# A change to a kernel

A Trainium2 kernel in raw Bass. Each change is traced through the code before it is run; then its result is given, and at the end why.

## The inputs

From the reference program:

~~~python
D_MODEL = 1024
BATCH = 1
SEQ = 256
DEPTH = 2
N_EVEN = (DEPTH + 1) // 2
N_ODD = DEPTH // 2
MLA_HEADS = 8
MLA_Q_RANK = 384
MLA_KV_RANK = 256
MLA_NOPE = 64
MLA_ROPE = 32
MLA_V = 64
MLA_QK = MLA_NOPE + MLA_ROPE
Q_BLOCK = 128
RET_HEADS = 8
RET_DK = 64
RET_DV = 64
RET_CHUNK = 128
RET_DECAY_BASE = 5.0
GLA_HEADS = 4
GLA_DK = 128
GLA_DV = 256
GLA_GATE_RANK = 16
GLA_TAU = 16.0
GLA_CHUNK = 64
D_FF = 2816
CONV_W = 3
ROPE_THETA = 10000.0
EPS = 1e-6
EVEN_SPLIT = (MLA_Q_RANK, MLA_KV_RANK, MLA_ROPE,
              RET_HEADS * RET_DK, RET_HEADS * RET_DK, RET_HEADS * RET_DV, RET_HEADS * RET_DV)
EVEN_IN = MLA_Q_RANK + MLA_KV_RANK + MLA_ROPE + 2 * RET_HEADS * RET_DK + 2 * RET_HEADS * RET_DV
EVEN_OUT = MLA_HEADS * MLA_V + RET_HEADS * RET_DV
ODD_SPLIT = (GLA_HEADS * GLA_DK, GLA_HEADS * GLA_DK, GLA_HEADS * GLA_DV, GLA_HEADS * GLA_DV,
             GLA_GATE_RANK, GLA_GATE_RANK)
ODD_OUT = GLA_HEADS * GLA_DV
GRID_W = 64
CTX_LEN = 256
ATT_HEADS = 8
def setup_inputs(seed=0):
    out = dict(first_inputs(seed))
    for name, value in second_inputs(seed + 1).items():
        if name != "x":
            out[name + "_2"] = value
    return out
def setup_inputs(seed=0):
    import zlib
    import numpy as np
    out = dict(_drawn_inputs(seed))
    spreads = {}
    factors = {'mla_q_norm': 8.0,
     'mla_kv_norm': 8.0,
     'mla_q_head_norm': 8.0,
     'mla_k_head_norm': 8.0,
     'ret_out_norm': 4.107,
     'gla_b_gate_fwd': 3.365,
     'gla_b_gate_bwd': 3.527,
     'gla_out_norm': 3.943,
     'ffn_conv_b': 3.226,
     'norm1_g_2': 7.67,
     'norm2_g_2': 5.42,
     'conv_b_2': 64.0,
     'attn_sink_2': 8.0,
     'g_att_2': 8.0,
     'g_ml_2': 8.0,
     'b_router_2': 6.631,
     'final_g_2': 7.998}
    for name, (base, spread) in spreads.items():
        noise = np.random.default_rng([zlib.crc32(name.encode()), seed]).standard_normal(out[name].shape)
        drawn = base * np.exp(spread * noise) if base else spread * noise
        out[name] = jnp.asarray(drawn.astype(out[name].dtype))
    for name, factor in factors.items():
        out[name] = (out[name] * factor).astype(out[name].dtype)
    return out
~~~

## The kernel

This version passes the check below. Parts that the changes do not touch are left out, as marked.

~~~python
from collections import namedtuple
from contextlib import ExitStack
import numpy as np
import concourse.bass as bass
from concourse import mybir
from concourse.alu_op_type import AluOpType as ALU
ACT = mybir.ActivationFunctionType
AX = mybir.AxisListType
F32 = mybir.dt.float32
I32 = mybir.dt.int32
F32R = mybir.dt.float32r
BF16 = mybir.dt.bfloat16
P = 128
T = 256
TT = T // P
D = 1024
KD = D // P
# ... lines 18 to 21 left out
MH, MQK, MNOPE, MROPE, MV = 8, 96, 64, 32, 64
# ... lines 23 to 29 left out
CAP = 15.0
# ... lines 31 to 36 left out
COLS = {}
NCOLS = 0
for _name, _n in (("mix_even", 8), ("mix_odd", 8), ("ffn", 16), ("conv_w", 132), ("conv_b", 44), ("q_norm", 3),
                  ("kv_norm", 2), ("ret_g", 4), ("gla_g", 8), ("norm1", 16), ("norm2", 16), ("b_mod", 96),
                  ("conv_w2", 40), ("conv_b2", 8), ("g_att", 8), ("g_ml", 8), ("final", 8), ("cond", 16),
                  ("b_gates", 8), ("qh", 1), ("kh", 1)):
    COLS[_name] = NCOLS
    NCOLS += _n
ROWS = {}
NROWS = 0
for _name, _n in (("qh", 96), ("kh", 96), ("theta", 16), ("sink", 16), ("b_router", 8)):
    ROWS[_name] = NROWS
    NROWS += _n
CST = {}
# ... lines 51 to 56 left out
NKEEP = CST["relp"]
# ... lines 58 to 68 left out
def expert_pieces(x):
    up = [[Piece(w, (0, x), r * 512, (r + 1) * 512, j * NM, (j + 1) * NM) for w in ("exp_w1_2", "exp_w3_2")]
          for j in range(NP) for r in range(2)]
    return up + [Piece("exp_w2_2", (0, x), c * 256, (c + 1) * 256, 0, D) for c in range(KF // 2)]
# ... lines 73 to 79 stand in the diff
assert sum(FILL.values()) == MOD_PIECES
ONE = [(0, q) for q in range(4)]
NORM = {"even": ONE, "ffn0": ONE, "odd": ONE, "ffn1": ONE, "n1_0": [(1, q) for q in range(4)] + ONE,
        "n2_0": [(hf, q) for q in range(4) for hf in range(2)], "n1_1": ONE + [(1, q) for q in range(4)],
        "n2_1": ONE, "final": ONE}
ROUTED = 80
MIXED = {"even": 0, "odd": 2, "mix0": 4, "mix1": 8}
def constants():
# ... lines 88 to 107 left out
    ang = np.stack([(tok // 64).astype(np.float32)[:, None] * inv16, (tok % 64).astype(np.float32)[:, None] * inv16], 1)
    axial = np.stack([np.cos(ang), np.sin(ang)], 1)
# ... lines 110 to 127 left out
class Lane:
    def __init__(self, engine, sig, name):
        self.engine, self.sig, self.order, self.steps, self.told = engine, sig, sig(name), 0, {}
    def step(self, ins):
        ins.then_inc(self.order, 1)
        self.steps += 1
        self.engine.wait_ge(self.order, self.steps)
    def tell(self, ins, name):
        ins.then_inc(self.sig(name), 1)
        self.told[name] = self.told.get(name, 0) + 1
        self.engine.wait_ge(self.sig(name), self.told[name])
    def wait(self, name, n):
        self.engine.wait_ge(self.sig(name), n)
def build(nc, A, out):
    ctx = ExitStack()
    with ctx:
        def sb(name, shape, dt=F32):
            return ctx.enter_context(nc.sbuf_tensor(name, shape, dt))
        sems = {}
        def sig(name):
            if name not in sems:
                sems[name] = ctx.enter_context(nc.semaphore(name))
            return sems[name]
        def sb_twice(name, shape):
            at = -(-nc.sbuf_base // 32) * 32
            return sb(name, shape), nc.alloc_sbuf_tensor_at(name + "_r", shape, F32R, offset=at)
        ring, ring_lo = sb_twice("ring", [P, SLOTS, SLOT])
        ring_hi = sb("ring_hi", [P, HIS, SLOT], F32R)
        res = sb("res", [P, 2, KD, T])
# ... lines 157 to 160 left out
        temp = sb("temp", [P, 1024])
        cst = sb("cst", [P, NKEEP])
        cols = sb("cols", [P, NCOLS])
        rows = sb("rows", [P, NROWS])
        mods = sb("mods", [P, 2, 48, 2])
        stat = sb("stat", [P, 96])
        passes = sb("passes", [P, 2], I32)
        ps = ctx.enter_context(nc.psum_tensor("ps", [P, 8, 512], F32))
        def keep(name, n):
            return cst[:, CST[name]:CST[name] + n]
        def col(name, i):
            return cols[:, COLS[name] + i:COLS[name] + i + 1]
        ident, ones = keep("ident", P), keep("ones", P)
        rstds = areaA[:, 10368:10880]
        warm = sb("warm", [P, 1])
# ... lines 176 to 195 left out
        kr = area(temp, 512, TT, MROPE)
        qsq, ksq = area(areaB, 0, TT * MH, MQK), area(areaB, 2048, TT * MH, MNOPE)
        rT = area(spare, 0, 8, T)
        decay = area(extra_f, 0, RH, TT, T)
        sdec = area(areaB, 0, 2, 2, TT * T)
        roT, rsq = area(areaB, 2048, 2, T), area(areaB, 2560, 2, TT * 2, RD)
        ang = area(temp, 0, TT, 48)
# ... lines 203 to 209 stand in the diff
        la = area(areaA, 8256, 2, TT, 512)
        gaT = area(areaA, 10880, T)
        kdT = area(areaB, 0, 2, TT, 512)
        glam = area(areaB, 2048, 6, P)
# ... lines 214 to 249 left out
        before, slots = moe_const[:, 0:P], moe_const[:, P:2 * P]
        xexp = [area(extra, 2048 * i, 2, KD, P) for i in range(2)]
        msil = area(temp, 0, 2, NM)
        mprod = area(temp, 512, 2, NM)
        mturn = area(areaA, 10240, 2, NM)
        combine, taken, rank = (stat[:, 16 * i:16 * i + 16].rearrange("p (t e) -> p t e", t=TT) for i in range(3))
        modrow = area(res[:, 1, :, :].rearrange("p k t -> p (k t)"), 0, 2, 256)
        cond32 = area(res[:, 1, :, :].rearrange("p k t -> p (k t)"), 512, KD, 32)
# ... lines 258 to 268 left out
        first_split = {}
# ... lines 270 to 273 left out
        RET_AT = [5, 7, 9, 11]
# ... lines 275 to 285 left out
        def _(pe):
# ... lines 287 to 501 left out
            def attend_mla():
# ... lines 503 to 528 left out
                def turn_ret(t, g):
                    pe.wait_ge(sig("ret_rope"), g + 1)
                    u = take("ret_T", t, g, bank=2)
                    for j in range(4):
# ... lines 533 to 538 stand in the diff
                    if n + 2 < len(MLA):
                        scores(n + 2)
                    fill(1)
                    turn_p(n)
                    if n:
                        pv(n - 1)
                    if n in RET_AT:
                        turn_ret(*divmod(RET_AT.index(n), 2))
                pv(len(MLA) - 1)
            def attend_pairs(l):
# ... lines 549 to 593 left out
                for n in range(len(hv)):
                    turn_p(n)
                    if n + 2 < len(hv):
                        scores(n + 2)
                    if n >= 2 and n % 2 == 0:
                        pv(n // 2 - 1)
                    if n >= 2 and n % 2 == 1:
# ... lines 601 to 607 stand in the diff
                for m2 in range(2):
                    m = mm(ps[:, u.bank, 2 * m2:2 * m2 + 2], modrow[:, i % 2, m2 * P:(m2 + 1) * P], keep("modsel", 2))
                full(m, u)
            filled = [0]
            def fill(n):
                for i in range(filled[0], filled[0] + n):
                    l, c = divmod(i, MOD_PIECES // 2)
                    v = chunk(Piece("w_mod_2", l, 0, D, c * 256, (c + 1) * 256), SLOT, "p (k c) -> p k c", k=8)
                    u = take("mod", i, bank=7)
                    for half in range(2):
                        for strip in range(4):
                            k = 2 * strip + half
                            m = mm(ps[32 * strip:32 * strip + 32, u.bank, 0:256], cond32[:, k, :], v[:, k, :],
                                   half == 0, half == 1)
                    full(m, u)
                    release_with(u)
# ... lines 624 to 631 stand in the diff
            w = ("w_in_even", 0)
            tokens("even_in", w, 0, 0, 512)
            tokens("even_in", w, 1, 512, EVEN["rq"])
            tokens("even_in", w, 2, EVEN["rq"], EVEN["rk"])
            parts(2, 2, "even")
# ... lines 637 to 644 left out
            tokens("even_in", w, 3, EVEN["rk"], EVEN["rv"])
# ... lines 646 to 654 left out
            tokens("even_in", w, 4, EVEN["rv"], EVEN["rg"])
# ... lines 656 to 664 left out
            tokens("even_in", w, 5, EVEN["rg"], EVEN["end"])
# ... lines 666 to 674 left out
            def ret_scores(p):
                us = [take("ret_s", p, hd, bank=2 * (p % 2) + hd) for hd in range(2)]
                if p == 0:
                    keep_warm(us[0], 4)
                    pe.wait_ge(sig("ret_T"), 4)
                    parts(5, 5, "even")
# ... lines 681 to 1077 left out
                scatter(NE - 1).then_inc(sig("scattered"), 1)
            pe.wait_ge(sig("scattered"), n_passes * 1)
            for u in moe_acc:
                pe.sem_inc(bank_full[u.bank], 1)
# ... lines 1082 to 1091 stand in the diff
                    sp.wait_ge(*chunks[n - SLOTS][2])
                end = at + P * size_of(src)
                sp.dma_start(view, A["stream"][at:end].rearrange("(p n) -> p n", p=P)).then_inc(slot_full[n % SLOTS], 16)
                at = end
            GROUP = NE // 2 * CPE
            def load_expert(group, n):
                e, c = divmod(n, CPE)
                slot = moe["plan"][n][0]
                sp.dma_start(ring[:, slot, :], A["experts"][group * (NE // 2) + e, c, :, :]).then_inc(slot_full[slot], 16)
            def opened(i, n):
                sem, value, per = moe["plan"][n - SLOTS][2]
                sp.wait_ge(sem, i * (per // 2) + value)
                sp.sem_inc(sig("slot_open"), 1)
            for n in range(SLOTS):
                sp.wait_ge(*chunks[moe["chunk"] + n - SLOTS][2])
                load_expert(0, n)
            sp.wait_ge(sig("passes"), 1)
            last = sp.value_load(passes[0:1, 1:2], min_val=1, max_val=3)
            with sp.Fori(0, last) as i:
# ... lines 1111 to 1116 left out
            for i in range(4):
                sp.wait_ge(sig("out_ready"), i + 1)
                sp.dma_start(out[:, 2 * i:2 * i + 2, :], h[:, 0, 2 * i:2 * i + 2, :]).then_inc(sig("out_stored"), 16)
            sp.wait_ge(sig("out_stored"), 64)
# ... lines 1121 to 1127 stand in the diff
                    hf, k = divmod(i, KD)
                    pool.wait_ge(sig("h_hi"), rested[0] + i + 1)
                    pool.tensor_tensor(h_lo[:, hf, k, :], h[:, hf, k, :], h_hi[:, hf, k, :].bitcast(F32),
                                       ALU.subtract).then_inc(sig("h_lo"), 1)
                rested[0] += n * KD
            h_rest(1)
            pool.dma_start(areaA[:, 10560:11072], C[:, CST["relp"]:CST["relp"] + 512]).then_inc(sig("even_loaded"), 16)
            pool.dma_start(areaB[:, 7424:7936], C[:, CST["relm"]:CST["relm"] + 512]).then_inc(sig("even_loaded"), 16)
# ... lines 1136 to 1139 left out
            for d, x in enumerate(("fwd", "bwd")):
                pool.dma_start(wg[GR * d:GR * d + GR, d, :], A[f"gla_w_gate_{x}"][0]).then_inc(sig("gla_const"), 16)
                pool.dma_start(wg[2 * GR:2 * GR + 1, d, :], A[f"gla_b_gate_{x}"]).then_inc(sig("gla_const"), 16)
            def split_hidden(n, src, hi, lo):
# ... lines 1144 to 1146 left out
                pool.tensor_tensor(lo, src, hi.bitcast(F32), ALU.subtract).then_inc(sig("hidden_ready"), 1)
# ... lines 1148 to 1154 left out
            pool.dma_start(res[:, 1, :, :], A["ctxT"]).then_inc(sig("ctx_loaded"), 16)
# ... lines 1156 to 1171 left out
            with pool.Fori(0, n_passes) as i:
                for e in range(NE):
                    for j in range(NP):
# ... lines 1175 to 1180 left out
                        pool.tensor_tensor(lo, mturn[:, n % 2, :], hi.bitcast(F32),
                                           ALU.subtract).then_inc(sig("moe_hidden"), 1)
# ... lines 1183 to 1191 left out
        def evacuate(lane, copy, ahead, first, last, tag, c0, c1, tiles, mine, dst, name):
            for j, a in enumerate(range(c0, c1, 512)):
                b = min(a + 512, c1)
                ahead(min(first + 2 * j + 4, last))
                for t in tiles:
                    if t % 2 == mine:
                        u = look(lane.engine, tag, j, t)
                        ins = copy(dst(t, a - c0, b - c0), ps[:, u.bank, 0:b - a])
# ... lines 1200 to 1215 left out
        def _(act):
            L = Lane(act, sig, "act_step")
            def copy(dst, src):
                return act.activation(dst, src, ACT.Copy)
            added = [0]
            def squares(tag, a=0, b=None):
                steps = NORM[tag]
                for i in range(a, len(steps) if b is None else b):
                    hf, q = steps[i]
                    if tag == "even":
                        L.wait("x_loaded", 16)
                    elif tag == "n1_0" and hf == 1:
                        L.wait("ctx_loaded", 16)
                    else:
                        added[0] += 1
                        L.wait("res_part", added[0])
                    if i >= 2:
                        L.wait("square_used", squares.before + i - 1)
                    L.tell(act.activation(temp[:, 512 * (i % 2):512 * (i % 2) + 512],
                                          res[:, hf, 2 * q:2 * q + 2, :].rearrange("p a b -> p (a b)"), ACT.Square),
                           "square")
                    if i == len(steps) - 1:
                        squares.before += len(steps) - 1
            squares.before = 0
            def preload(function):
                L.step(act.activation(warm[:, :], ones[:, 0:1], function))
            def root(tag, a=0):
                squares(tag, a)
                u, n = look(act, "norm", tag), T * len({hf for hf, _ in NORM[tag]})
                free(L, act.activation(rstds[:, 0:n], ps[:, u.bank, 0:n], ACT.Sqrt, bias=eps, scale=1.0 / D), u,
                     "root_ready")
            def rstd(v, n):
                L.step(act.activation(v, v, ACT.Sqrt, bias=eps, scale=1.0 / n))
            def attend_mla():
                for n, (t, hd) in enumerate(MLA):
# ... lines 1251 to 1254 left out
                    free(L, act.activation(mla_p[:, n % 3, :], ps[:, u.bank, 0:T], ACT.Exp, bias=stat[:, n:n + 1],
                                           scale=MQK ** -0.5, accum_out=stat[:, 16 + n:17 + n]), u, "att_p")
                    fill(1)
                    if n % 2:
# ... lines 1259 to 1266 stand in the diff
            def attend_pairs(l):
                hv = halves(l)
                def copy_pT(n):
# ... lines 1270 to 1272 left out
                    free(L, copy(pair_pT[:, j % 2, 1, 0:hv[n].keys, (n % 2) * P:(n % 2 + 1) * P],
                                 ps[:, u.bank, 0:hv[n].keys * P].rearrange("p (k c) -> p k c", c=P)), u, "pair_pT_act")
                for n, w in enumerate(hv):
                    L.wait("pair_m", 16 * l + n + 1)
                    for hd in range(2):
# ... lines 1278 to 1280 left out
                        free(L, act.activation(pair_p[:, 2 * (n % 2) + hd, 0:w.keys * P], ps[:, u.bank, 0:w.keys * P],
                                               ACT.Exp, bias=pair_neg[:, i:i + 1], scale=AD ** -0.5,
# ... lines 1283 to 1290 left out
                    if n in (2, 3):
                        hi_upto(first_split[f"out{l}"] + n - 1)
                copy_pT(len(hv) - 1)
            def weights_hi(j):
# ... lines 1295 to 1299 left out
                L.tell(copy(ring_hi[:, j % HIS, 0:size], ring[:, n % SLOTS, 0:size]), "weights_hi")
            his, rounded = [0], [0]
            def hi_upto(n):
                while his[0] < n:
                    weights_hi(his[0])
                    his[0] += 1
            def h_rounded(n):
                for i in range(n * KD):
                    hf, k = divmod(i, KD)
                    L.wait("h_raw", rounded[0] + i + 1)
                    L.tell(copy(h_hi[:, hf, k, :], h[:, hf, k, :]), "h_hi")
                rounded[0] += n * KD
            def pairs_hi(tag, fps, gain):
                for fp in fps:
                    u = look(act, tag, "mixT", fp)
                    if gain(2 * fp) is None:
                        L.tell(copy(h_hi[:, 0, 2 * fp:2 * fp + 2, :],
                                    ps[:, u.bank, :].rearrange("p (a b) -> p a b", a=2)), "mixT_hi")
                        continue
                    for f in (2 * fp, 2 * fp + 1):
                        L.tell(act.activation(h_hi[:, 0, f, :], ps[:, u.bank, (f % 2) * T:(f % 2 + 1) * T], ACT.Copy,
                                              scale=gain(f)), "mixT_hi")
            def mixT_hi(tag, tiles, gain):
                for t in tiles:
                    for g in range(2):
                        u = look(act, tag, "mixT", t, g)
                        for j in range(4):
                            f = 4 * g + j
                            dst, src = h_hi[:, t // 2, f, (t % 2) * P:(t % 2 + 1) * P], ps[:, u.bank, j * P:(j + 1) * P]
                            scale = 1.0 if gain(f) is None else gain(f)
                            L.tell(act.activation(dst, src, ACT.Copy, scale=scale), "mixT_hi")
            filled = [0]
            def turned_mod(i):
                l, c = divmod(i, MOD_PIECES // 2)
                u = look(act, "modT", i)
                free(L, copy(mods[:, l, 2 * c:2 * c + 2, :], ps[:, u.bank, 0:4].rearrange("p (a b) -> p a b", a=2)), u)
            def fill(n):
                for i in range(filled[0], filled[0] + n):
                    u = look(act, "mod", i)
                    free(L, copy(modrow[:, i % 2, :], ps[:, u.bank, 0:256]), u, "mod_row")
# ... lines 1340 to 1361 stand in the diff
            hi_upto(j + 4)
            part_copy("even_in", pe_, 0, 0, 512)
            hi_upto(j + 6)
            part_copy("even_in", pe_, 1, 512, EVEN["rq"])
            L.wait("part_dve", PARTS["even_dve"] + 2)
            for t in range(TT):
                for i, (a, n) in enumerate(((0, CQ), (CQ, CKV), (EVEN["kr"], MROPE))):
                    L.step(act.activation(qsq[:, 0:4, :].rearrange("p a b -> p (a b)")[:, 0:n], pe_[:, t, a:a + n], ACT.Square,
# ... lines 1370 to 1373 left out
            hi_upto(j + 8)
            part_copy("even_in", pe_, 2, EVEN["rq"], EVEN["rk"])
            for g in range(3):
                u = look(act, "mla_cT", g)
                for f in range(2 * g, min(2 * g + 2, 5)):
                    gain = col("q_norm", f) if f < 3 else col("kv_norm", f - 3)
                    ins = act.activation(cT[:, f, :], ps[:, u.bank, (f % 2) * T:(f % 2 + 1) * T], ACT.Copy, scale=gain)
                    if f == min(2 * g + 1, 4):
                        free(L, ins, u, "mla_cT")
                    else:
                        L.step(ins)
            hi_upto(j + 10)
            part_copy("even_in", pe_, 3, EVEN["rk"], EVEN["rv"])
            L.wait("latent_scale", 1)
            for half in range(2):
                for t in range(TT):
                    u = look(act, "mla_q", t, half)
                    dst = qh[:, t, 4 * half:4 * half + 4, :].rearrange("p a b -> p (a b)")
                    free(L, act.activation(dst, ps[:, u.bank, 0:384], ACT.Copy, scale=stat[:, t:t + 1]), u)
            L.tell(act.activation(qsq, qh.rearrange("p t h d -> p (t h) d"), ACT.Square), "heads_sq")
            hi_upto(j + 11)
# ... lines 1395 to 1397 left out
            hi_upto(j + 12)
            part_copy("even_in", pe_, 4, EVEN["rv"], EVEN["rg"])
            for half in range(2):
                for t in range(TT):
                    u = look(act, "mla_kv", t, half)
                    dst = kv[:, t, 4 * half:4 * half + 4, :].rearrange("p a b -> p (a b)")
                    free(L, act.activation(dst, ps[:, u.bank, :], ACT.Copy, scale=stat[:, 2 + t:3 + t]), u)
# ... lines 1405 to 1408 left out
            preload(ACT.Silu)
            for t in range(TT):
                u = look(act, "even_in", 5, t)
                free(L, act.activation(pe_[:, t, EVEN["rg"]:EVEN["end"]], ps[:, u.bank, :], ACT.Silu), u, "part_act")
            act.sem_inc(sig("proj_act"), 1)
            preload(ACT.Exp)
            for t in range(TT):
                for g in range(2):
                    u = look(act, "mla", "qT", t, g)
                    free(L, act.activation(qT[0:MQK, 4 * g:4 * g + 4, t * P:(t + 1) * P],
                                           ps[0:MQK, u.bank, :].rearrange("p (a b) -> p a b", a=4), ACT.Copy,
                                           scale=col("qh", 0)[0:MQK, :]), u, "mla_qT")
            attend_mla()
            preload(ACT.Sqrt)
            def ret_oT(p):
                u = look(act, "ret_o", p)
                free(L, copy(roT[:, p % 2, :], ps[:, u.bank, 0:T]), u, "ret_oT")
# ... lines 1426 to 1562 left out
            for l in range(2):
# ... lines 1564 to 1571 left out
                for g in range(4):
                    ins = act.activation(gates[0:4, g, :], ps[32 * g:32 * g + 4, u.bank, :], ACT.Tanh,
                                         bias=cols[0:4, COLS["b_gates"] + 4 * l + g:COLS["b_gates"] + 4 * l + g + 1],
                                         scale=1.0 / CAP)
# ... lines 1576 to 1682 left out
            def expert_hi(i, n):
# ... lines 1684 to 1687 left out
                copy(ring_hi[:, (moe["split"] + n) % HIS, :], ring[:, s, :]).then_inc(sig("weights_hi"), 1)
            def expert_out(e):
                act.activation(yexp[0], ps[:, 2:4, :].rearrange("p a b -> p (a b)"), ACT.Copy,
                               scale=wcur[:, e % 2:e % 2 + 1]).then_inc(sig("yexp_hi"), 1)
# ... lines 1692 to 1727 left out
        def _(dve):
            L = Lane(dve, sig, "dve_step")
            S, TTN, TS, STT = L.step, dve.tensor_tensor, dve.tensor_scalar, dve.scalar_tensor_tensor
            def copy(dst, src):
                return dve.tensor_copy(dst, src)
# ... lines 1733 to 1735 left out
            def norm(n, gain, shift=None, name="h_ready", split=False):
                norms[0] += 1
                rs = rstds[:, 0:n * T]
                L.wait("root_ready", norms[0])
                S(dve.reciprocal(rs, rs))
                for i in range(n * KD):
                    hf, k = divmod(i, KD)
                    if shift:
                        if k % 4 == 0:
                            S(TTN(h[:, hf, k:k + 4, :], res[:, hf, k:k + 4, :],
                                  bc(rs[:, hf * T:(hf + 1) * T], 1, [P, 4, T]), ALU.mult))
                        ins = TS(h[:, hf, k, :], h[:, hf, k, :], gain(hf, k), shift(hf, k), ALU.mult, ALU.add)
                    else:
                        ins = STT(out=h[:, hf, k, :], in0=res[:, hf, k, :], scalar=gain(hf, k),
                                  in1=rs[:, hf * T:(hf + 1) * T], op0=ALU.mult, op1=ALU.mult)
                    if split:
                        L.tell(ins, "h_raw")
                    else:
                        S(ins)
                    if name == "out_ready" and k % 2:
                        dve.sem_inc(sig(name), 1)
                if name != "out_ready":
                    dve.sem_inc(sig(name), 1)
# ... lines 1759 to 1767 left out
            def lo_upto(n):
                while los[0] < n:
                    weights_lo(los[0])
                    los[0] += 1
# ... lines 1772 to 1809 left out
            def attend_pairs(l):
# ... lines 1811 to 1824 left out
                def copy_pT(n):
# ... lines 1826 to 1828 left out
                    free(L, copy(pair_pT[:, j % 2, 0, 0:hv[n].keys, (n % 2) * P:(n % 2 + 1) * P],
                                 ps[:, u.bank, 0:hv[n].keys * P].rearrange("p (k c) -> p k c", c=P)), u, "pair_pT_dve")
                def heads(j):
                    u = look(dve, "pair", l, "o", j)
                    free(L, copy(pair_oT[:, j % 2, :], ps[:, u.bank, 0:T]), u, "pair_oT")
                    sl = slice(4 * j, 4 * j + 4)
                    L.wait("pair_esink", 8 * l + j + 1)
                    S(TTN(pair_den[:, sl], pair_den[:, sl], pair_sink[:, sl], ALU.add))
# ... lines 1837 to 1848 left out
                for n in range(len(hv)):
# ... lines 1850 to 1856 left out
                    if n in (3, 5):
                        lo_upto(first_split[f"out{l}"] + n // 2)
                heads(len(hv) // 2 - 1)
                output(len(hv) // 2 - 1)
            def pairs_lo(tag, fps, gain):
                for fp in fps:
                    u = look(dve, tag, "mixT", fp)
                    if gain(2 * fp) is None:
                        turned[0] += 1
                        L.wait("mixT_hi", turned[0])
                        free(L, TTN(h_lo[:, 0, 2 * fp:2 * fp + 2, :], ps[:, u.bank, :].rearrange("p (a b) -> p a b", a=2),
                                    h_hi[:, 0, 2 * fp:2 * fp + 2, :].bitcast(F32), ALU.subtract), u, "mixT_ready")
# ... lines 1869 to 1871 left out
                    for f in (2 * fp, 2 * fp + 1):
                        ins = STT(out=h_lo[:, 0, f, :], in0=ps[:, u.bank, (f % 2) * T:(f % 2 + 1) * T], scalar=gain(f),
                                  in1=h_hi[:, 0, f, :].bitcast(F32), op0=ALU.mult, op1=ALU.subtract)
# ... lines 1875 to 1878 left out
            def mixT(tag, tiles, gain):
                for t in tiles:
                    for g in range(2):
                        u = look(dve, tag, "mixT", t, g)
                        for j in range(4):
# ... lines 1884 to 1889 left out
                            if gain(f) is None:
                                ins = TTN(h_lo[at], src, hi, ALU.subtract)
                            else:
                                ins = STT(out=h_lo[at], in0=src, scalar=gain(f), in1=hi, op0=ALU.mult,
                                          op1=ALU.subtract)
                            if j < 3:
                                S(ins)
# ... lines 1897 to 1921 stand in the diff
            TWO_PI = 2 * np.pi
            c1 = 6.28125
            c2 = 0.0019350051879882812
            c3 = float(TWO_PI - c1 - c2)
            magic = 1.5 * 2.0 ** 23
            S(TS(angn, ang, float(1 / TWO_PI), None, ALU.mult))
            S(TS(angn, angn, magic, None, ALU.add))
            S(TS(angn, angn, -magic, None, ALU.add))
# ... lines 1930 to 1945 stand in the diff
            def ret_rope(a):
                x = pe_[:, :, a:a + 512].rearrange("p t (h d) -> p t h d", d=RD)
                x1, x2 = x[:, :, :, 0:32], x[:, :, :, 32:64]
                c, s = (bc(w[:, :, 16:48], 2, [P, TT, RH, 32]) for w in (cos, sin))
# ... lines 1950 to 1952 left out
            lo_upto(j + 4)
            part_copy("even_in", pe_, 0, 0, 512)
            lo_upto(j + 6)
            part_copy("even_in", pe_, 1, 512, EVEN["rq"])
# ... lines 1957 to 1959 left out
            small = [area(temp, 576 + 32 * i, TT, 16) for i in range(2)]
            rope(x[:, :, 0:16], x[:, :, 16:32], kr[:, :, 0:16], kr[:, :, 16:32], turns[:, 4], turns[:, 5], small[0], small[1],
                 turns[:, 6], turns[:, 7])
            lo_upto(j + 8)
            part_copy("even_in", pe_, 2, EVEN["rq"], EVEN["rk"])
            L.wait("part_act", PARTS["even_act"] + 3)
            ret_rope(EVEN["rq"])
            lo_upto(j + 10)
            part_copy("even_in", pe_, 3, EVEN["rk"], EVEN["rv"])
# ... lines 1969 to 1971 left out
            S(dve.tensor_reduce(stat[:, 16:32], qsq, AX.X, ALU.add))
            dve.sem_inc(sig("heads_sumsq"), 1)
            lo_upto(j + 11)
# ... lines 1975 to 1979 left out
            t1, t2 = (area(temp, 256 * i, TT, MH, 16) for i in range(2))
            rope(x1, x2, x1, x2, w[0], w[1], t1, t2, w[2], w[3])
            dve.sem_inc(sig("mla_heads"), 1)
            lo_upto(j + 12)
            part_copy("even_in", pe_, 4, EVEN["rv"], EVEN["rg"])
            L.wait("heads_sq", 2)
            S(dve.tensor_reduce(stat[:, 32:48], ksq, AX.X, ALU.add))
            v = stat[:, 32:48].rearrange("p (t h) -> p t h", t=TT)
            S(TTN(v, v, bc(stat[:, 4:6], 2, [P, TT, MH]), ALU.add))
# ... lines 1989 to 1995 left out
            for t in range(TT):
                for g in range(2):
                    u = look(dve, "mla", "kT", t, g)
                    free(L, TS(kT[0:MQK, 4 * g:4 * g + 4, t * P:(t + 1) * P],
                               ps[0:MQK, u.bank, :].rearrange("p (a b) -> p a b", a=4), col("kh", 0)[0:MQK, :], None,
                               ALU.mult), u, "mla_kT")
            L.wait("even_loaded", 48)
            attend_mla()
            L.wait("part_act", PARTS["even_act"] + 7)
            for n in range(6):
                if n < 4:
                    for hd in range(2):
                        u = look(dve, "ret_s", n, hd)
# ... lines 2009 to 2011 left out
                        free(L, STT(out=sdec[:, n % 2, hd, :], in0=ps[:, u.bank, :], scalar=RD ** -0.5,
                                    in1=decay[:, 2 * n + hd, :, :].rearrange("p a b -> p (a b)"), op0=ALU.mult,
                                    op1=ALU.mult), u, "ret_sdec")
                if n == 3:
                    pairs_lo("even", (0, 1), lambda f: None)
                if 1 <= n <= 4:
# ... lines 2018 to 2020 left out
                    S(dve.tensor_reduce(stat[:, 4 * p:4 * p + 4], rsq[:, p % 2, :, :], AX.X, ALU.add))
                    dve.sem_inc(sig("heads_sumsq"), 1)
                    if n == 4:
                        lo_upto(first_split["even_out"] + 1)
# ... lines 2025 to 2033 left out
            pairs_lo("even", (2, 3), lambda f: col("ret_g", f - 4))
            def add_out(tag, after):
                for m in range(KD):
                    lo_upto(first_split[tag] + min(m // 2 + 3, 4))
                    if m == KD - 2:
                        lo_upto(first_split[after] + 1)
                    u = look(dve, tag, m)
                    free(L, TTN(res[:, 0, m, :], ps[:, u.bank, 0:T], res[:, 0, m, :], ALU.add), u,
                         "res_part" if m % 2 else None)
                dve.sem_inc(sig("residual"), 1)
            add_out("even_out", "ffn0")
            def modulations():
                L.wait("mod_done", 1)
                bm = cols[:, COLS["b_mod"]:COLS["b_mod"] + 96]
                m = mods[:, :, :, :].rearrange("p l c x -> p (l c) x")
                S(TTN(m, m, bc(bm, 2, [P, 96, 2]), ALU.add))
                for l in range(2):
                    for j, name in ((1, "norm1"), (4, "norm2")):
                        g = cols[:, COLS[name] + 8 * l:COLS[name] + 8 * l + 8]
                        m = mods[:, l, 8 * j:8 * j + 8, :]
                        S(STT(out=m, in0=m, scalar=1.0, in1=bc(g, 2, [P, 8, 2]), op0=ALU.add, op1=ALU.mult))
            def ffn1(l):
                j = first_split[f"ffn{l}"]
                norm(1, lambda hf, k: col("ffn", 8 * l + k), split=True)
                lo_upto(j + 2)
# ... lines 2059 to 2065 left out
                for m in range(KF):
                    u = look(dve, f"ffn{l}", "up", m)
                    x, y = ps[:, u.bank, 0:T], fconv[:, m % 2, 0:T]
                    w = [col("conv_w", (3 * l + i) * KF + m) for i in range(3)]
                    S(TS(y, x, w[1], col("conv_b", KF * l + m), ALU.mult, ALU.add))
                    S(STT(out=y[:, 1:T], in0=x[:, 0:T - 1], scalar=w[0], in1=y[:, 1:T], op0=ALU.mult, op1=ALU.add))
                    L.tell(STT(out=y[:, 0:T - 1], in0=x[:, 1:T], scalar=w[2], in1=y[:, 0:T - 1],
                               op0=ALU.mult, op1=ALU.add), "conv1")
# ... lines 2074 to 2408 left out
            def gathered_share(dst, bank):
                copy(wcur[:, dst:dst + 1], ps[:, bank, T:T + 1]).then_inc(sig("wcur"), 1)
                copy(put_back[:, dst, :], ps[:, bank, 0:T]).then_inc(sig("wcur"), 1)
# ... lines 2412 to 2414 left out
            def expert_lo(i, n):
                s, j = moe["plan"][n][0], moe["split"] + n
                dve.wait_ge(sig("weights_hi"), i * (NE * CPE) + (j + 1))
                TTN(ring_lo[:, s, :], ring[:, s, :], ring_hi[:, j % HIS, :].bitcast(F32),
                    ALU.subtract).then_inc(sig("weights_lo"), 1)
            def expert_out(e):
                STT(out=yexp[1], in0=ps[:, 2:4, :].rearrange("p a b -> p (a b)"), scalar=wcur[:, e % 2:e % 2 + 1],
                    in1=yexp[0].bitcast(F32), op0=ALU.mult, op1=ALU.subtract).then_inc(sig("yexp"), 1)
            n_passes = dve.value_load(passes[0:1, 0:1], min_val=1, max_val=2)
            with dve.Fori(0, n_passes) as i:
# ... lines 2425 to 2431 left out
                for e in range(NE):
# ... lines 2433 to 2436 left out
                    if e == NE - 1:
                        r_ = rank.rearrange("p t e -> p (t e)")
                        TS(r_, r_, -float(P), None, ALU.add).then_inc(sig("rank"), 1)
# ... lines 2440 to 2476 left out
STREAMED = ["w_in_even", "mla_w_uq", "mla_w_ukv", "w_out_even", "w_in_odd", "w_out_odd", "ffn_w_up", "ffn_w_down",
            "w_mod_2", "w_in_2", "w_out_2", "ffn_w1_2", "ffn_w3_2", "ffn_w2_2", "w_router_2"]
SMALL = ["gla_w_gate_fwd", "gla_b_gate_fwd", "gla_w_gate_bwd", "gla_b_gate_bwd"]
def kernel(**inputs):
# ... lines 2481 to 2484 left out
    I = {k: _np.asarray(v) for k, v in inputs.items()}
# ... lines 2486 to 2490 left out
    bg = _np.zeros((P, 8), _np.float32)
# ... lines 2492 to 2499 left out
    rows = [I["mla_q_head_norm"], I["mla_k_head_norm"], I["ret_theta_fwd"], I["ret_theta_bwd"], I["attn_sink_2"],
# ... lines 2501 to 2511 left out
    A, feed = {}, {}
    for name, a in arrays.items():
        feed[f"in_{name}"] = a
        A[name] = nc.dram_tensor(f"in_{name}", a.shape, _mybir.dt.from_np(a.dtype), kind="ExternalInput").ap()
    out = nc.dram_tensor("out_xT", (P, KD, T), F32, kind="ExternalOutput").ap()
    A["stream"] = nc.dram_tensor("in_stream", (sum(I[w].size for w in STREAMED) + 2 * D * (P - 16),), F32, kind="ExternalInput").ap()
# ... lines 2518 to 2521 left out
~~~

## The check

Each version is built for the chip and then run in the instruction-level simulator with its race detector on. The run must end, and the outputs must be finite and agree with the reference within bounds. A version can fail by a data race, a semaphore race, a deadlock, NaN or inf, wrong values, a read of memory that it has not written, or a refusal by the build. The simulator fills memory that was never written with NaN and refuses most reads of bytes that still belong to an earlier tile. The race detector takes semaphore waits and drains, with what follows from them, as order. Queue order serves between TensorE's matmuls and transposes, except in the row-tile case below; on another engine it does not order a compute instruction's write after an earlier compute instruction's read, whatever the distance. It also counts as data races, when nothing orders them, two engines on one PSUM bank and 32-partition quadrant, reads included; two matmuls from different row tiles of one tiling mode into one bank and quadrant; and two Pool instructions in which different Q7 cores both read or both write the same 16 partitions, the cores being counted from each operand's start partition. A wait on an engine's compute instruction covers its earlier compute instructions. Most reads of SBUF or PSUM bytes last written under another tensor's name are refused, padding included.

## Change 1, to the kernel above

~~~diff
--- before.py
+++ after.py
@@ -73,7 +73,7 @@
 PROJ = {"even_in": 1, "odd_in": 2, "q0": 3, "kv0": 4, "mv0": 5, "o0": 6, "q1": 7, "kv1": 8, "mv1": 9, "o1": 10}
 HALVES = [16, 8]
 MOD_PIECES = 48
-FILL = {"start": 3, "attention": 16, "ret": 2, "even_mix": 2, "ffn0": 6, "odd": 1, "gla_gates": 2, "gla": 8,
+FILL = {"attention": 16, "ret": 4, "even_mix": 3, "ffn0": 6, "odd": 1, "gla_gates": 2, "gla": 8,
         "odd_mix": 3, "ffn1": 5}
 FFN_FILL = [range(4, 22, 4), range(4, 18, 4)]
 PARTS = {"even_act": 0, "even_dve": 0, "odd_act": 7, "odd_dve": 5}
@@ -203,7 +203,7 @@
         angn = area(temp, 96, TT, 48)
         sin = area(areaA, 11088, TT, 48)
         cos = area(areaA, 11184, TT, 48)
-        posi = temp[:, 192:194].bitcast(I32)
+        posi = sb("positions", [P, 2], I32)
         posf = temp[:, 194:196]
         po = area(areaA, 0, TT, ODD["end"])
         gqk = area(areaA, 6208, 8, T)
@@ -533,6 +533,7 @@
                         a = EVEN["rq"] + 512 * g + P * j
                         m = pe.transpose(ps[:, u.bank, j * P:(j + 1) * P], pe_[:, t, a:a + P], ident)
                     full(m, u)
+                pe.wait_ge(sig("setup_act"), 2)
                 scores(0)
                 scores(1)
                 for n in range(len(MLA)):
@@ -601,7 +602,7 @@
                         back(n // 2 - 1)
                 pv(len(hv) // 2 - 1)
                 back(len(hv) // 2 - 1)
-            pe.wait_ge(sig("const_loaded"), 48)
+            pe.wait_ge(sig("cst_loaded"), 16)
             def turn_mod(i):
                 pe.wait_ge(sig("mod_row"), i + 1)
                 u = take("modT", i, bank=6)
@@ -624,8 +625,6 @@
                     if i:
                         turn_mod(i - 1)
                 filled[0] += n
-            pe.wait_ge(sig("setup_act"), 1)
-            fill(FILL["start"])
             sum_squares("even")
             first_split["even_in"] = len(splits)
             h_split(1)
@@ -1082,10 +1081,10 @@
             sum_squares("final")
         @block.sync
         def _(sp):
-            sp.dma_start(cst[:, :], A["consts"][:, 0:NKEEP]).then_inc(sig("const_loaded"), 16)
+            sp.dma_start(cst[:, :], A["consts"][:, 0:NKEEP]).then_inc(sig("cst_loaded"), 16)
+            sp.dma_start(res[:, 0, :, :], A["xT"]).then_inc(sig("x_loaded"), 16)
             sp.dma_start(cols[:, :], A["cols"]).then_inc(sig("const_loaded"), 16)
             sp.dma_start(rows[:, :], A["rows"].partition_broadcast(P)).then_inc(sig("const_loaded"), 16)
-            sp.dma_start(res[:, 0, :, :], A["xT"]).then_inc(sig("x_loaded"), 16)
             at = 0
             for n, (src, view, _, _) in enumerate(chunks):
                 if n >= SLOTS:
@@ -1121,7 +1120,7 @@
         @block.gpsimd
         def _(pool):
             C = A["consts"]
-            pool.dma_start(posi, A["pos"]).then_inc(sig("even_loaded"), 16)
+            pool.dma_start(posi[:, :], A["pos"]).then_inc(sig("even_loaded"), 16)
             rested = [0]
             def h_rest(n):
                 for i in range(n * KD):
@@ -1259,8 +1258,8 @@
                         x = n // 2
                         L.wait("ret_e", x + 1)
                         L.tell(act.activation(decay[:, x, :, :], decay[:, x, :, :], ACT.Exp), "ret_d")
-                    if n in RET_AT:
-                        t, g = divmod(RET_AT.index(n), 2)
+                    if n - 1 in RET_AT:
+                        t, g = divmod(RET_AT.index(n - 1), 2)
                         u = look(act, "ret_T", t, g)
                         free(L, copy(rT[:, 4 * g:4 * g + 4, t * P:(t + 1) * P],
                                      ps[:, u.bank, :].rearrange("p (a b) -> p a b", a=4)), u, "ret_T")
@@ -1340,22 +1339,25 @@
                     if i:
                         turned_mod(i - 1)
                 filled[0] += n
-            act.wait_ge(sig("const_loaded"), 48)
+            act.wait_ge(sig("cst_loaded"), 16)
+            preload(ACT.Sqrt)
+            squares("even")
+            j = first_split["even_in"]
+            hi_upto(j + 1)
+            root("even", 4)
+            hi_upto(j + 2)
+            h_rounded(1)
+            hi_upto(j + 4)
+            L.wait("setup_dve", 2)
+            L.step(act.activation(sin, ang, ACT.Sin))
+            L.tell(act.activation(cos, ang, ACT.Sin, scale=0.5), "setup_act")
+            act.wait_ge(sig("const_loaded"), 32)
             c = cols[:, COLS["cond"]:COLS["cond"] + 16].rearrange("p (k x) -> p k x", x=2)
-            L.wait("setup_dve", 1)
             L.tell(act.activation(cond32[:, :, 0:2], c, ACT.Silu), "setup_act")
             u16 = stat[:, 80:96]
             L.step(act.activation(u16, rows[:, ROWS["theta"]:ROWS["theta"] + 16], ACT.Exp, scale=-float(np.log(2.0))))
             L.tell(act.activation(temp[:, 256:272], u16, ACT.Ln, scale=-1.0, bias=1.0), "setup_act")
-            L.wait("setup_dve", 2)
-            L.step(act.activation(sin, ang, ACT.Sin))
-            L.tell(act.activation(cos, ang, ACT.Sin, scale=0.5), "setup_act")
-            fill(FILL["start"])
-            j = first_split["even_in"]
-            hi_upto(j + 2)
             preload(ACT.Sqrt)
-            root("even")
-            h_rounded(1)
             def part_copy(tag, dst, i, a, b):
                 u = look(act, tag, i, 0)
                 free(L, copy(dst[:, 0, a:b], ps[:, u.bank, 0:b - a]), u, "part_act")
@@ -1897,25 +1899,12 @@
                             else:
                                 free(L, ins, u, "mixT_ready")
             L.tell(dve.memset(cond32, 0.0), "setup_dve")
-            L.wait("const_loaded", 48)
-            neg_sink = rows[:, ROWS["sink"]:ROWS["sink"] + 16]
-            S(TS(neg_sink, neg_sink, -1.0, None, ALU.mult))
-            bg = cols[:, COLS["b_gates"]:COLS["b_gates"] + 8]
-            S(TS(bg, bg, 1.0 / CAP, None, ALU.mult))
-            L.wait("setup_act", 2)
-            u16, ln16 = stat[:, 80:96], temp[:, 256:272]
-            ser, small = temp[:, 272:288], temp[:, 288:304]
-            S(TS(ser, u16, 1.0 / 7, 1.0 / 6, ALU.mult, ALU.add))
-            for n in (5, 4, 3, 2, 1):
-                S(TTN(ser, ser, u16, ALU.mult))
-                S(TS(ser, ser, 1.0 / n, None, ALU.add))
-            S(STT(out=ser, in0=ser, scalar=-1.0, in1=u16, op0=ALU.mult, op1=ALU.mult))
-            S(TS(small, u16, 1.0 / 16, None, ALU.is_lt))
-            S(TTN(ser, ser, ln16, ALU.subtract))
-            S(TTN(ser, ser, small, ALU.mult))
-            S(TTN(u16, ser, ln16, ALU.add))
+            L.wait("const_loaded", 32)
+            j = first_split["even_in"]
+            lo_upto(j + 1)
+            norm(1, lambda hf, k: col("mix_even", k), split=True)
             L.wait("even_loaded", 16)
-            S(copy(posf, posi))
+            S(copy(posf, posi[:, :]))
             inv = cst[:, CST["inv"]:CST["inv"] + 48]
             for t in range(TT):
                 S(TS(ang[:, t, :], inv, posf[:, t:t + 1], None, ALU.mult))
@@ -1930,16 +1919,30 @@
             for cc in (c1, c2, c3):
                 S(STT(out=ang, in0=angn, scalar=-cc, in1=ang, op0=ALU.mult, op1=ALU.add))
             L.tell(TS(ang, ang, 3.141592, -3.141592, ALU.min, ALU.max), "setup_dve")
-            L.wait("setup_act", 3)
+            neg_sink = rows[:, ROWS["sink"]:ROWS["sink"] + 16]
+            S(TS(neg_sink, neg_sink, -1.0, None, ALU.mult))
+            bg = cols[:, COLS["b_gates"]:COLS["b_gates"] + 8]
+            S(TS(bg, bg, 1.0 / CAP, None, ALU.mult))
+            lo_upto(j + 4)
+            L.wait("setup_act", 1)
             S(TTN(cos, cos, cos, ALU.mult))
             S(TS(cos, cos, -2.0, 1.0, ALU.mult, ALU.add))
             for i, name in enumerate(("qh", "kh")):
                 for n in range(4):
                     g = rows[:, ROWS[name] + MNOPE + 16 * (n // 2):ROWS[name] + MNOPE + 16 * (n // 2) + 16]
                     S(TTN(turns[:, 4 * i + n, :, :], (cos, sin)[n % 2][:, :, 0:16], bc(g, 1, [P, TT, 16]), ALU.mult))
-            j = first_split["even_in"]
-            lo_upto(j + 2)
-            norm(1, lambda hf, k: col("mix_even", k), split=True)
+            L.wait("setup_act", 3)
+            u16, ln16 = stat[:, 80:96], temp[:, 256:272]
+            ser, small = temp[:, 272:288], temp[:, 288:304]
+            S(TS(ser, u16, 1.0 / 7, 1.0 / 6, ALU.mult, ALU.add))
+            for n in (5, 4, 3, 2, 1):
+                S(TTN(ser, ser, u16, ALU.mult))
+                S(TS(ser, ser, 1.0 / n, None, ALU.add))
+            S(STT(out=ser, in0=ser, scalar=-1.0, in1=u16, op0=ALU.mult, op1=ALU.mult))
+            S(TS(small, u16, 1.0 / 16, None, ALU.is_lt))
+            S(TTN(ser, ser, ln16, ALU.subtract))
+            S(TTN(ser, ser, small, ALU.mult))
+            S(TTN(u16, ser, ln16, ALU.add))
             def part_copy(tag, dst, i, a, b):
                 u = look(dve, tag, i, 1)
                 free(L, copy(dst[:, 1, a:b], ps[:, u.bank, 0:b - a]), u, "part_dve")
~~~

### Trace

1. The hunks in order:
   - `FILL`: drops "start", "ret" 2→4, "even_mix" 2→3.
   - `posi`: from `temp[:, 192:194]` to an own `[P, 2]` I32 tensor.
   - PE: `setup_act` ≥ 2 moves in front of `scores(0)` of the MLA attention; `const_loaded` 48 becomes `cst_loaded` 16; the start fill goes.
   - SP: `cst` on `cst_loaded`; `xT` issued second; `cols` and `rows` on `const_loaded`, 32 in all.
   - Pool: the position DMA writes the new tensor, still on `even_loaded`.
   - ACT attention: the `ret_T` copies move one trip later.
   - ACT start: squares, root and `h_rounded` come first; sin/cos, then cond Silu, then theta Exp/Ln follow.
   - DVE: `norm` comes before position angles, sink and gate scaling, turns and theta series.

2. Counts. The old sum is 3+16+2+2+6+1+2+8+3+5 = 48. The new one is 16+4+3+6+1+2+8+3+5 = 48, so the assert holds. `fill` takes its index from `filled[0]`, which now begins at 0 in attention on both PE and ACT. The sites that spend "ret" and "even_mix" are left out.

3. Split semaphores. Does DVE read `cst` unordered? It waits only for `const_loaded` 32, then reads `inv = cst[...]`. Before that read, `norm` waits for `root_ready`. ACT reaches that after `act.wait_ge(sig("cst_loaded"), 16)`, so the `cst` load is covered. `res[:, 0]` is covered likewise, through `L.wait("x_loaded", 16)` in `squares`. `gain` reads `cols` after `const_loaded` 32, which only two DMAs of 16 feed: full total, no ambiguity. ACT reads `cols` for cond and `rows` for theta after its own wait for 32.

4. `temp`. `squares("even")` writes columns 0:512 on i=0 and 2 and 512:1024 on i=1 and 3. DVE later writes `ang` 0:96, `angn` 96:192, `posf` 194:196, and 272:304. Can these meet the PE reads of the squares? `root_ready` follows ACT's wait for the finished norm bank, and those matmuls consumed all four squares. DVE passes `root_ready` before it touches `temp`. ACT's Ln output at 256:272 comes after `root` on ACT. The position DMA no longer lands in `temp`, so early squares cannot overwrite it. `positions` costs 8 bytes before padding, and its DMA is its writer under that name.

5. `setup_dve` and `setup_act`. DVE tells 1 after the `cond32` memset and 2 after the clamp. ACT waits for 2, which covers the memset before Silu. ACT tells 1 after cos (the sin step precedes it), 2 after cond32, 3 after Ln. DVE squares cos after 1 and reads `u16` and `ln16` after 3. PE waits for 2 before the first `fill(1)`. The numbers match the new order.

6. Could ACT's `hi_upto(j + 4)` before `L.wait("setup_dve", 2)` deadlock? Should a `ring_hi` slot need PE progress, PE needs `h_lo` and the low weights. `h_rounded(1)` is already done; DVE runs `lo_upto(j + 1)` before `norm`, and `lo_upto(j + 4)` before its wait for `setup_act`. DVE's path to `setup_dve` 2 needs only `root_ready`, `h_raw` on itself and `even_loaded`. No cycle shows. `root("even", 4)` calls `squares(tag, 4)` over an empty range, so no square is told twice.

7. `ret_T`. RET_AT is 5, 7, 9, 11; PE transposes on those trips and ACT copies on 6, 8, 10, 12, all below 16. At PE n=7 the take of bank 2 needs ACT's copy from n=6. That copy follows `fill(1)` for mod piece 6, which PE issued at n=6. This closes for the printed users of bank 2; the score banks are in left-out lines.

8. `even_loaded`. Pool's order is:
   `pool.dma_start(posi[:, :], A["pos"]).then_inc(sig("even_loaded"), 16)`, then `h_rest(1)`, then the `relp` DMA with `then_inc(sig("even_loaded"), 16)`, then `relm` with the same.
   Pool never waits for the position load in these lines. DVE has `L.wait("even_loaded", 16)` and then `S(copy(posf, posi[:, :]))`. Which increments can make that 16?

9. The order before the change. DVE waited for 16 and only then ran `norm`. `h_rest(1)` waits for `h_hi` 1..8; each `h_hi` follows ACT's wait for `h_raw`, and `h_raw` came from that `norm`. So the `relp` DMA could be issued only after DVE had passed the wait, and the 16 could come from positions alone.

10. The order after the change, by hand. DVE runs `norm(1, ..., split=True)`: trip i=0 tells `h_raw` 1, i=4 tells 5, i=7 tells 8. ACT's `h_rounded(1)` gives `h_hi` 1..8 and depends on nothing after the norm. Pool subtracts eight times, its last wait being `h_hi` 8, and issues `relp` and `relm`. DVE after `h_raw` 8 goes to `L.wait("even_loaded", 16)`. Nothing puts that wait before Pool's `relp` issue.

11. Could some other path restore the order? `h_hi` needs `h_raw`, `weights_hi` work and `root`; ACT's wait for `setup_dve` 2 stands after `h_rounded(1)`. Pool's `h_rest(1)` waits only for `h_hi`. Does queue order serve between the two Pool DMAs? The Trainium skill's DMA page says a DMA's +1s come from engines that finish independently, that two DMAs in flight sharing one semaphore can fill each other's count, and that only the completion semaphore orders them. Position increments below 16 plus some of `relp`'s can therefore meet the wait. The `relp` increment itself is unordered with it. The long norm makes this unlikely in time but supplies no order. This one follows through to a failure: a semaphore race, with the read of `positions` unprotected behind it.

12. Destinations of those loads. `relp` covers `areaA[:, 10560:11072]`; `rstds[:, 0:256]` is 10368:10624 and overlaps. The last norm read precedes `h_raw` 8, hence `h_hi` 8 and the load, so it is ordered. `sin` starts at 11088 and `cos` at 11184, past 11072. The later `L.wait("even_loaded", 48)` takes the total of three DMAs and is sound.

13. Weighing. The value orders, `temp` reuse and split constant semaphores hold. The `even_loaded` ≥ 16 wait lost the chain that kept `relp` behind it, in every schedule's order graph, and it comes early in the kernel. The same gap could be named a data race on `positions`, but the ambiguous wait is the root and is met first. The forecast is a semaphore race on `even_loaded`.

Verdict before the run: it fails with a semaphore race (chance of passing: 9 in 100).

### Result

The version failed with a semaphore race.

~~~text
SemaphoreRace: Pool (I-18237) increments semaphore 196:even_loaded from 16 to 32 and is not ordered after DVE (I-24313)'s wait for it >= 16, which can be met by Pool (I-18220) (incremented it to 16) and also by this update: on hardware the wait may pass after either.
~~~

## Trying a fix

Steps 8 to 11 found this fault: I-18220 is the position DMA's increment of 196:even_loaded, I-18237 the `relp` DMA's from 16 to 32, and I-24313 DVE's wait. A Pool wait before `relp` restores the order and leaves the total of 48 alone.

~~~diff
--- before.py
+++ after.py
@@ -1131,4 +1131,5 @@
                 rested[0] += n * KD
             h_rest(1)
+            pool.wait_ge(sig("even_loaded"), 16)
             pool.dma_start(areaA[:, 10560:11072], C[:, CST["relp"]:CST["relp"] + 512]).then_inc(sig("even_loaded"), 16)
             pool.dma_start(areaB[:, 7424:7936], C[:, CST["relm"]:CST["relm"] + 512]).then_inc(sig("even_loaded"), 16)
~~~

At Pool's wait only the position DMA can have supplied 16. The `relp` and `relm` increments then follow the increments that DVE's wait counted, so that wait is safe and `positions` has landed. The position DMA depends on nothing, so no cycle arises; no count, buffer or semaphore is added. The remaining risk is a later fault of the reordered start, in a `ring_hi` slot or left-out reader, hidden by this early stop. Chance of passing: 84 in 100.

The patched version passed the check.

The run confirms that the patch closes the reported race and that no other fault shows in the simulator; the patched version was not run on a chip. The patch cures the fault: `relp` is issued only once the position load has given its full 16, so no increment of `relp` or `relm` can help to meet DVE's wait. It gives up the overlap of the position load with those two loads, and Pool's later work also stands behind the wait. The reordered start stays whole.

## Why change 1 failed

An increment that a wait for at least a count did not count is safe when it is ordered after the wait, or after the increments that the wait counted. It races when it is ordered after neither and can help to meet the wait in place of a counted one. The message states the first half, and the patched version passes by the second.

Before the change the first half held: DVE passed its wait before `norm`, and `h_rest(1)` needed that `norm`, so `relp` stood behind the wait.

A chip is exposed too: the DMA page of the Trainium skill says each engine posts its +1 independently, and reports stale reads on trn2 when two DMAs in flight share a semaphore. DVE could then copy `posi` before all partitions land. The positions load has the whole norm as a head start, but a head start is not an order. This was not run on hardware.

The trace in hindsight. The forecast was right, by the real cause. Steps 8 to 11 decided it, and the message confirms the pair.

Two side statements are false. Step 1: "`setup_act` ≥ 2 moves"; the removed PE wait was for 1, and the one for 2 is new. Step 6: DVE's path "needs only `root_ready`, `h_raw` on itself and `even_loaded`"; it also needs `const_loaded` 32, and `lo_upto(j + 1)` stands on it.

Steps 2, 6 and 7 rested partly on left-out lines (the other fill sites, the weight splits, the score banks). The patched version's pass settles those doubts for the simulator, since its one added line leaves those parts alone.

To carry over. When a wait for a partial count of a shared semaphore is moved past work that another queue waits on, check whether that work was what held a later increment of the semaphore behind the wait. If it was, order that increment after the wait or after the increments that the wait counts.
